# A change to a kernel

A Trainium2 kernel in raw Bass. Each change is traced through the code before it is run; then its result is given, and at the end why.

## The inputs

From the reference program:

~~~python
D_MODEL = 2048
BATCH = 1
SEQ = 256
DEPTH = 1
DEC_BATCH = 8
DEC_SEQ = 4
PAST_LEN = 2048
PAGE_SIZE = 128
MIX_A = D_MODEL // 2
MIX_B = D_MODEL - MIX_A
A_HEAD = 64
A_HEADS = MIX_A // A_HEAD
A_DECAY_RANK = 64
A_ICL_RANK = 64
A_GATE_RANK = 128
A_GN_EPS = A_HEAD * 1e-5
B_HEADS = 4
B_DV = MIX_B // B_HEADS
B_DQK = B_DV // 2
B_CONV = 4
B_CHUNK = 64
PEER_HEADS = 8
PEER_NKEYS = 128
PEER_NEXP = PEER_NKEYS * PEER_NKEYS
PEER_DKEY = 256
PEER_TOPK = 16
PEER_BLOCK = 128
NORM_EPS = 1e-6
A_SHIFT_COLS = 3 * MIX_A + A_DECAY_RANK + A_ICL_RANK + A_GATE_RANK
B_QK_COLS = 2 * B_HEADS * B_DQK
B_REST_COLS = 2 * MIX_B + 2 * B_HEADS
N_IN = A_SHIFT_COLS + B_QK_COLS + B_REST_COLS
A_SPLITS = (MIX_A, 2 * MIX_A, 3 * MIX_A, 3 * MIX_A + A_DECAY_RANK, 3 * MIX_A + A_DECAY_RANK + A_ICL_RANK)
B_SPLITS = (MIX_B, 2 * MIX_B, 2 * MIX_B + B_HEADS)
kernel_name = 'hybrid_rwkv7_mlstm_peer_step'
~~~

The reference program's inputs, by name, type and shape:

~~~text
x_prompt: float32 [1, 256, 2048]
x_sample: float32 [8, 4, 2048]
c_prompt: float32 [1, 2048]
c_sample: float32 [8, 2048]
state_rwkv_shift: float32 [1, 8, 3328]
state_rwkv_wkv: float32 [1, 8, 16, 64, 64]
state_mlstm_conv: float32 [1, 8, 3, 1024]
state_mlstm_C: float32 [1, 8, 4, 128, 256]
state_mlstm_n: float32 [1, 8, 4, 128]
state_mlstm_m: float32 [1, 8, 4]
w_ada: float32 [1, 2048, 12288]
b_ada: float32 [1, 12288]
norm_mix_g: float32 [1, 2048]
w_in: float32 [1, 2048, 6408]
a_mu: float32 [1, 3328]
a_w0: float32 [1, 1024]
a_w2: float32 [1, 64, 1024]
a_a0: float32 [1, 1024]
a_a2: float32 [1, 64, 1024]
a_g2: float32 [1, 128, 1024]
a_kk: float32 [1, 1024]
a_ka: float32 [1, 1024]
a_rk: float32 [1, 16, 64]
a_lnw: float32 [1, 1024]
a_lnb: float32 [1, 1024]
b_conv_w: float32 [1, 4, 1024]
b_conv_b: float32 [1, 1024]
b_ig_bias: float32 [1, 4]
b_fg_bias: float32 [1, 4]
b_norm_g: float32 [1, 1024]
w_out: float32 [1, 2048, 2048]
norm_ffn_g: float32 [1, 2048]
peer_wq: float32 [1, 2048, 2048]
peer_keys: float32 [1, 2, 8, 128, 128]
peer_u: float32 [1, 16384, 2048]
peer_v: float32 [1, 16384, 2048]
w_ada_final: float32 [2048, 4096]
b_ada_final: float32 [4096]
norm_final_g: float32 [2048]
~~~

## The kernel

This version passes the check below. Parts that the changes do not touch are left out, as marked.

~~~python
import math
from contextlib import ExitStack
import numpy as np
import concourse.bass as bass
from concourse import mybir
F32 = mybir.dt.float32
F32R = mybir.dt.float32r
U32 = mybir.dt.uint32
ALU = mybir.AluOpType
ACT = mybir.ActivationFunctionType
AX = mybir.AxisListType
P = 128
D = 2048
KT = D // P
TP, NB, TS = 256, 8, 4
SM = NB * TS
N = TP + SM
NS = NB + 1
MIX = D // 2
MT = MIX // P
AH, AHD = 16, 64
SHIFT = 3 * MIX + 256
AT = SHIFT // P
BH, DQK, DV = 4, 128, 256
# ... lines 25 to 30 left out
def columns(sizes):
    at, out = 0, {}
    for name, n in sizes:
        out[name] = (at, n)
        at += n
    return out, at
CST0, CST0_N = columns([("ident", P), ("ones", P), ("iota", P)])
LEVELS = 7
CST1, CST1_N = columns([
    ("blk", P), ("level", LEVELS * P), ("strict", P), ("incl", P), ("slevel", 2 * SM), ("sstrict", SM), ("sincl", SM),
    ("seq", NB), ("wreset", N), ("breset", N), ("mreset", N), ("sel", BH * P), ("fold", 16), ("seqcol", NB * SM)])
PRM, PRM_N = columns([
    ("mu", AT), ("w0", MT), ("a0", MT), ("kk", MT), ("ka", MT), ("rk", MT), ("lnw", MT), ("lnb", MT),
    ("convw", CONV * MT), ("convb", MT), ("bnorm", MT), ("gmix", KT), ("gffn", KT), ("gfin", KT),
    ("bada", 8 * KT), ("gatebias", 1), ("eps", 1), ("gneps", 1), ("zero", 1)])
ARENA = 53208
RING_SLOTS = 4
M_CST0 = 0
M_MODS = M_CST0 + CST0_N
M_PRM = M_MODS + 8 * KT * NS
M_RING = (M_PRM + PRM_N + 7) // 8 * 8
# ... lines 52 to 58 stand in the diff
M_YMIX = M_ADAS + D
M_H = M_YMIX + KT * N
M_Q = M_H + KT * N
QUARTER = NK // 4
M_HI2 = M_BASE
M_H2 = M_HI2 + 2 * D
# ... lines 65 to 113 left out
    def link(self, ins):
        self.n = self.n + 1
        ins.then_inc(self.sem, 1)
        self.eng.wait_ge(self.sem, self.n)
def build(nc, T):
    ctx = ExitStack()
    with ctx:
        kept = ctx.enter_context(nc.sbuf_tensor("kept", [P, M_BASE], F32))
        staged = ctx.enter_context(nc.sbuf_tensor("staged", [P, ARENA - M_BASE], F32))
        ps = [ctx.enter_context(nc.psum_tensor(f"bank{i}", [P, 512], F32)) for i in range(8)]
        sems = {}
        def S(name):
            if name not in sems:
                sems[name] = ctx.enter_context(nc.semaphore(name))
            return sems[name]
        def words(at, *dims, rows=P, first=0):
            mem, at = (kept, at) if at < M_BASE else (staged, at - M_BASE)
            v = mem[first:first + rows, at:at + math.prod(dims)]
            if len(dims) > 1:
                names = "abcd"[:len(dims)]
                v = v.rearrange(f"p ({' '.join(names)}) -> p {' '.join(names)}", **dict(zip(names[1:], dims[1:])))
            return v
        def cst0(name, rows=P):
# ... lines 137 to 139 left out
        def prm(name, i=None, n=1, rows=P, first=0):
            at, size = PRM[name]
            return words(M_PRM + at + (i or 0), n if i is not None else size, rows=rows, first=first)
        def aux(name, *dims, rows=P):
            return words(M_AUX + AUX[name][0], *(dims or (AUX[name][1],)), rows=rows)
        def over(v, axis, n):
            v = v.unsqueeze(axis)
            return v.broadcast_to([n if i == axis else d for i, d in enumerate(v.shape)])
        ident, ones, iota = cst0("ident"), cst0("ones"), cst0("iota")
        blk = cst1("blk")
        mods = words(M_MODS, 8, KT, NS)
        SH_A, SC_A, G_A, SH_C, SC_C, G_C, SH_F, SC_F = range(8)
# ... lines 152 to 155 left out
        hT = words(M_H, KT, N)
        xT = words(M_Q, KT, N)
        xsq = words(M_Q + KT * N, KT, N)
        rms = words(M_Q + 2 * KT * N, 2, N)
        gain = words(M_Q + 2 * KT * N + 2 * N, KT, NS)
# ... lines 161 to 164 left out
        ZQS = ZQW + 5
        zq = words(q0, 2, ZQS)
        conv = words(q0 + 2 * ZQS, 2, ZQS)
# ... lines 168 to 177 left out
        q4 = q3 + MT * NS * 3 + AT * NS + NS
        ZXW = TP + 1 + NB * 5
# ... lines 180 to 192 left out
        DW = TP + P + SM
        dd = words(q0, 2, DW)
        qw = words(q0 + 2 * DW, 2, SM)
        assert 2 * DW + 2 * SM <= 4 * ZQS
# ... lines 197 to 203 stand in the diff
        q10 = q8 + 2 * N + BH * NS
        cring = words(M_H, 2, NB, DV)
        za = ARENA - (2 * MT + 2) * N
        assert q10 <= za, (q10, za)
# ... lines 208 to 224 left out
        cen_s = words(m2 + 3 * MT * CH, MT, NB)
        m3 = m2 + 3 * MT * CH + MT * NB
# ... lines 227 to 232 left out
        gram = words(M_H, HG, 4, L)
        Ti = words(m1 + flat, HG, L)
        Tt = words(m1 + flat + HG * L, HG, L)
        X = words(M_AUX + AUX["w2"][0], HG, L)
# ... lines 237 to 243 stand in the diff
        Ti_s = words(m1 + flat, HG, SM, rows=SM)
        Tt_s = words(m1 + flat + HG * L, HG, SM, rows=SM)
        X_s = words(M_AUX + AUX["w2"][0], HG, SM, rows=SM)
        masked_s = words(M_AUX + AUX["a2"][0], HG, SM, rows=SM)
        W_s = words(M_AUX + AUX["a2"][0], HW, rows=SM)
        SA_s = words(M_AUX + AUX["a2"][0] + HW, HW, rows=SM)
        wkv_s = words(M_Q, MT, NB, AHD)
        bk_s = words(m3 + 2 * MT * AHD, HW, rows=2 * SM)
        bk_rows = [words(m3 + 2 * MT * AHD, HW, rows=SM, first=SM * q) for q in range(2)]
        sam = words(M_Q + MT * NB * AHD, 4, NB, AHD, rows=2 * SM)
        sam_rows = [words(M_Q + MT * NB * AHD, 4, NB, AHD, rows=SM, first=SM * q) for q in range(2)]
# ... lines 255 to 291 left out
        gain3 = words(M_ACTS + 2 * KT * N + 2 * N, KT, NS)
# ... lines 293 to 301 left out
        ring_lo = parts("ring_lo", M_RING, RING_SLOTS, D)
        hi_front = [parts("hi_front0", M_ADAS, D), parts("hi_front1", q5, D)]
        hi_peer = parts("hi_peer", M_HI2, 2, D)
        h_hi, h_lo = parts("h_hi", q5 + D, KT, N), parts("h_lo", M_H, KT, N)
        assert q5 + D + KT * N <= za
        y_hi, y_lo = parts("y_hi", m_yhi, KT, N), parts("y_lo", M_YMIX, KT, N)
        h2_hi, h2_lo = parts("h2_hi", M_H2HI, KT, N), parts("h2_lo", M_H2, KT, N)
        act_hi, act_lo = parts("act_hi", M_VACT, 2, 2, N), parts("act_lo", M_VACT + 4 * N, 2, 2, N)
# ... lines 310 to 319 stand in the diff
        SEG = QUARTER
        segments = [("u", 0), ("u", 1), ("v", 0), ("u", 2), ("v", 1), ("u", 3), ("v", 2), ("v", 3)]
        n_end = n_p + len(segments) * SEG
        landed = [S(f"slot{i}_landed") for i in range(RING_SLOTS)]
        used = S("weights_used")
# ... lines 325 to 331 stand in the diff
        def hi_slot(n):
            return hi_front[n % 2] if n < n_ada1 else hi_peer[:, n % 2]
        class Inverse:
            def __init__(self, it):
# ... lines 336 to 341 left out
                self.t_sum = (4 * (LEVELS - 2) + 2) * prompt + sample
                self.t_added = (4 * (LEVELS - 1) + 2) * prompt + 3 * sample
            def each(self, eng, middle, last):
                if self.levels > 2:
# ... lines 346 to 352 stand in the diff
            def load(n, src, i=0, wait=True):
                if wait:
                    sp.wait_ge(used, i * RING_SLOTS + (n - RING_SLOTS + 1))
                sp.dma_start(ring[n % RING_SLOTS], src).then_inc(landed[n % RING_SLOTS], 16)
            def ada(j):
                part = ada_order[j]
                w, at = (T["w_ada"], part * D) if part < 6 else (T["w_adaf"], (part - 6) * D)
                for kt in range(KT):
                    n = (n_ada0 + j * KT if j < 2 else n_ada1 + (j - 2) * KT) + kt
                    load(n, w[kt * P:(kt + 1) * P, at:at + D], wait=n >= RING_SLOTS)
            def tiles(n, src, count, at=0):
                with sp.Fori(0, count // RING_SLOTS) as i:
                    for j in range(RING_SLOTS):
                        load(n + j, src[bass.ds(i * RING_SLOTS + (at + j), 1)].rearrange("o p c -> (o p) c"), i)
            def load_gates(q, i, slot):
                sp.wait_ge(S("gates_applied"), i * 2 + (8 * (q - 1) + slot + 1))
                at = bass.ds(i * (2 * CHUNK * QUARTER) + slot * CHUNK * QUARTER, CHUNK * QUARTER)
# ... lines 370 to 379 stand in the diff
            tiles(n_q, T["w_q"], KT)
            v_dram = T["peer_v"].rearrange("(a b) d -> b a d", b=NK)
            for s, (what, q) in enumerate(segments):
                n0 = n_p + s * SEG
# ... lines 384 to 386 left out
                if what == "u" and q < 2:
                    tiles(n0, T["peer_u"], SEG, q * QUARTER)
                elif what == "u":
                    with sp.Fori(0, SEG // 8) as i:
                        for j in range(8):
                            load(n0 + j, T["peer_u"][bass.ds(i * 8 + (q * QUARTER + j), 1)].rearrange("o p c -> (o p) c"),
# ... lines 393 to 395 left out
                else:
                    for half in range(2):
                        with sp.Fori(0, SEG // 16) as i:
                            for j in range(8):
                                n = n0 + half * SEG // 2 + j
                                src = v_dram[bass.ds(i * 16 + (q * QUARTER + 2 * j), 2), :,
                                             half * D // 2:(half + 1) * D // 2]
                                sp.wait_ge(used, i * 8 + (n - RING_SLOTS + 1))
# ... lines 404 to 407 left out
            for half in range(2):
                sp.wait_ge(S("y_done"), half + 1)
                sp.wait_ge(S("y_done_act"), half + 1)
                sp.dma_start(T["y"][:, half * 8:(half + 1) * 8], yn[:, half * 8:(half + 1) * 8]).then_inc(S("y_stored"), 16)
            sp.wait_ge(S("y_stored"), 32)
        @block.gpsimd
        def _(pool):
            for name, count in (("z_free", 2), ("zq_free", 2), ("zx_free", 2), ("out_free", 2), ("q_free", 2),
# ... lines 416 to 421 stand in the diff
                pool.dma_start(T["c_p"][h], c_out[:, h % 2]).then_inc(S(f"cp_stored{h % 2}"), 16)
            def lo(n, i=0):
                for c in range(2):
                    cols = slice(c * D // 2, (c + 1) * D // 2)
                    pool.wait_ge(S("hi_ready"), i * 8 + (2 * dense_index(n) + c + 1))
                    pool.tensor_tensor(ring_lo[:, n % RING_SLOTS, cols], ring[n % RING_SLOTS][:, cols],
                                       hi_slot(n)[:, cols].bitcast(F32), ALU.subtract).then_inc(S("lo_ready"), 1)
            def lo_tiles(n, count):
                with pool.Fori(0, count // RING_SLOTS) as i:
# ... lines 431 to 439 stand in the diff
                pool.dma_start(cring[:, h % 2], T["c0"][h]).then_inc(S(f"c_landed{h % 2}"), 16)
                if h >= 1:
                    store_c(h - 1)
                if h == 1:
                    pool.dma_start(T["m_all"], mo).then_inc(S("small_stored"), 16)
                    pool.dma_start(T["conv_all"], cvo).then_inc(S("small_stored"), 16)
                    pool.dma_start(T["shift_all"], sho).then_inc(S("small_stored"), 16)
            store_c(BH - 1)
            pool.wait_ge(S("c_new"), BH)
            pool.dma_start(T["n_all"], n_out).then_inc(S("small_stored"), 16)
# ... lines 450 to 454 left out
            pool.dma_start(T["wkv_p"], state).then_inc(S("wkv_stored"), 16)
            pool.dma_start(wkv_s, T["wkv0"]).then_inc(S("wkv_landed"), 16)
            pool.wait_ge(S("wkv_new"), MT)
            pool.dma_start(T["wkv_s"], wkv_s).then_inc(S("wkv_stored"), 16)
            pool.wait_ge(S("wkv_stored"), 32)
            pool.wait_ge(S("gated"), MT)
            pool.dma_start(x1, T["x"]).then_inc(S("x_again"), 16)
            pool.dma_start(keys, T["keys"]).then_inc(S("keys_landed"), 16)
# ... lines 463 to 466 left out
        def _(pe):
            def matmul(out, lhsT, rhs, start=True, stop=True):
                return pe.matmul(out, lhsT, rhs, start=start, stop=stop)
            def turn(out, in_):
                return pe.transpose(out, in_, ident[0:in_.shape[0], 0:in_.shape[0]])
            def norm_sum(sq, first, bank, parts, step=0):
                for kt in range(parts):
                    if kt == 0 or step:
                        pe.wait_ge(S("squares"), first + kt * step)
# ... lines 476 to 482 left out
            def ada_quarter(j, quarter):
                if quarter == 0 and j > 0:
                    if j != 2:
                        ada_turn(j - 1)
                    pe.wait_ge(S("mods_raw"), j)
                for kt in range(4 * quarter, 4 * quarter + 4):
# ... lines 489 to 494 left out
                    mm.then_inc(used, 1)
# ... lines 496 to 499 left out
            def dense(n, hi, lo, i, bank, split=None):
                w_hi, w_lo = hi_slot(n), ring_lo[:, n % RING_SLOTS]
                for kt in range(KT):
                    if kt % 8 == 0:
                        pe.wait_ge(S("lo_ready"), i * 8 + (2 * dense_index(n) + kt // 8 + 1))
                        if split:
                            pe.wait_ge(S("act_split"), 2 * split - 1 + kt // 8)
                    cols = slice(kt * P, (kt + 1) * P)
                    for e, (w, a) in enumerate(((w_hi, hi), (w_hi, lo), (w_lo, hi))):
                        mm = matmul(ps[bank][:, 0:N], w[:, cols], a[:, kt, :], kt == 0 and e == 0,
                                    kt == KT - 1 and e == 2)
                mm.then_inc(used, 1)
# ... lines 512 to 517 left out
            for q in range(4):
                ada_quarter(0, q)
            pe.wait_ge(S("const_in"), 48)
            norm_sum(xsq, 1, 0, KT)
# ... lines 522 to 546 stand in the diff
                if u >= 2:
                    pe.wait_ge(S("bc_done"), u - 1)
                matmul(ps[2 + u % 2][:, 0:N], cst1("sel", BH, P, rows=BH)[:, h, :],
                       row["em" if q else "mx"]).then_inc(S("bc_ready"), 1)
# ... lines 551 to 571 left out
            for h in range(BH):
# ... lines 573 to 605 left out
                for u in range(NS):
                    if u >= 3 or h > 0:
                        pe.wait_ge(S("upd_used"), h * NS + u - 2)
# ... lines 609 to 615 left out
                pe.wait_ge(S("upd_used"), (h + 1) * NS)
# ... lines 617 to 625 left out
            def head_sums(src, ready, made, taken):
                pe.wait_ge(S(ready), 1)
# ... lines 628 to 769 left out
            for f in range(MT):
# ... lines 771 to 774 left out
                matmul(ps[f % 2][:, 0:N], blk, tn[:, f % 2, :]).then_inc(S("var_sum"), 1)
                matmul(ps[2 + f % 2][:, 0:N], aux("g2")[:, f * P:(f + 1) * P], low[:, 1, :]).then_inc(S("gate_sum"), 1)
# ... lines 777 to 809 left out
            def u_segment(s, q):
                n0 = n_p + s * SEG
# ... lines 812 to 817 left out
            def v_tile(n, i, first, last, taken):
# ... lines 819 to 832 left out
                mm.then_inc(used, 1)
            def v_segment(s, q):
                n0 = n_p + s * SEG
# ... lines 836 to 862 left out
        def _(act):
            chain = Chain(act, S("act_step"))
            eps = prm("eps", 0)
            def activate(out, in_, func, **kw):
                return act.activation(out, in_, func, **kw)
            def copy(out, in_):
                return act.activation(out, in_, ACT.Copy)
            def root(out, in_, scale, bias):
                return act.activation(out, in_, ACT.Sqrt, bias=bias, scale=scale)
            def norm_root(roots, c, bank):
                act.wait_ge(S("square_sum"), c)
                root(roots[:, 0, :], ps[bank][:, 0:N], 1.0 / D, eps).then_inc(S("norm_root"), 1)
            def affine(dst, gains, shift, c, half, done):
                act.wait_ge(S("xn_ready"), 2 * (c - 1) + half + 1)
                for kt in range(half * 8 + 1, half * 8 + 8, 2):
                    ins = activate(dst[:, kt, 0:TP], dst[:, kt, 0:TP], ACT.Identity, bias=mods[:, shift, kt, 0:1],
                                   scale=gains[:, kt, 0:1])
                ins.then_inc(done, 1)
            def affine_split(dst, dst_hi, gains, shift, c):
                for half in range(2):
                    affine(dst, gains, shift, c, half, S("h_ready_act"))
                    for ready in ("h_ready", "h_ready_act"):
                        act.wait_ge(S(ready), 2 * (c - 1) + half + 1)
                    split_hi(dst, dst_hi, half)
            def ada_take(j):
                act.wait_ge(used, (n_ada0 + (j + 1) * KT) if j < 2 else (n_ada1 + (j - 1) * KT))
# ... lines 889 to 891 left out
            def ada_store(j):
                act.wait_ge(S("ada_turned"), j + 1)
                copy(mods[:, ada_order[j]].rearrange("p k s -> p (k s)"), ps[4][:, 0:KT * NS]).then_inc(S("mods_raw"), 1)
# ... lines 895 to 902 left out
            def hi(n, i=0):
                act.wait_ge(landed[n % RING_SLOTS], (i + (n // RING_SLOTS + 1)) * 16)
                if n >= n_z + 2:
                    act.wait_ge(used, i * 4 + (n - 1))
                for c in range(2):
                    cols = slice(c * D // 2, (c + 1) * D // 2)
                    copy(hi_slot(n)[:, cols], ring[n % RING_SLOTS][:, cols]).then_inc(S("hi_ready"), 1)
            def split_hi(src, dst, half):
                copy(dst[:, half * 8:(half + 1) * 8], src[:, half * 8:(half + 1) * 8]).then_inc(S("act_hi"), 1)
            act.dma_start(craw, T["c"]).then_inc(S("cond_in"), 16)
            act.dma_start(words(M_PRM, PRM_N), T["prm"]).then_inc(S("const_in"), 16)
            act.dma_start(words(M_CST0, CST0_N), T["cst0"]).then_inc(S("const_in"), 16)
# ... lines 915 to 925 stand in the diff
            act.wait_ge(S("x_in"), 32)
            for kt in range(KT):
                ins = activate(xsq[:, kt, :], xT[:, kt, :], ACT.Square)
            ins.then_inc(S("squares"), 1)
            ada_take(0)
            norm_root(rms, 1, 0)
            ada_store(0)
            ada_take(1)
# ... lines 934 to 948 stand in the diff
                    copy(zqs[:, j % 2, :, 0:3],
                         conv0[:, bass.ds(i * 4 + j, 1)].rearrange("p o b t -> p (o b) t")).then_inc(S("zq_full"), 1)
                    act.wait_ge(S("conv_ready"), i * 4 + (j + 1))
# ... lines 952 to 964 stand in the diff
            chain.link(activate(row["t"], row["t"], ACT.Exp, scale=-1.0))
            activate(row["t"], row["t"], ACT.Ln, bias=ones[0:BH, 0:1]).then_inc(S("row_ln"), 1)
            act.wait_ge(S("row_done"), 1)
            activate(row["em"], row["m"], ACT.Exp, scale=-1.0)
            activate(row["ws"], row["ws"], ACT.Exp)
            activate(row["wi"][:, 0:SM], row["wi"][:, 0:SM], ACT.Exp).then_inc(S("row_exp"), 1)
# ... lines 971 to 979 stand in the diff
                src = shift0[:, n] if isinstance(i, int) else shift0[:, bass.ds(i * 4 + n, 1)].rearrange("p o b -> p (o b)")
                copy(zxs[:, j % 2, :, 0], src).then_inc(S("zx_full"), 1)
            with act.Fori(0, 6) as i:
# ... lines 983 to 986 left out
            act.wait_ge(S("zx_free"), AT + 2)
            activate(low[0:64, 0, :], low[0:64, 0, :], ACT.Tanh)
            activate(low[:, 1, :], low[:, 1, :], ACT.Sigmoid).then_inc(S("low_ready"), 1)
# ... lines 990 to 992 left out
            for h in range(BH):
                ada_more(1)
                act.wait_ge(S("d_ready"), h + 1)
                activate(dd[:, 0, 0:TP + P], dd[:, 0, 0:TP + P], ACT.Exp, scale=-1.0)
                activate(dd[0:SM, 0, TP + P:DW], dd[0:SM, 0, TP + P:DW], ACT.Exp, scale=-1.0).then_inc(S("d_exp"), 1)
                ada_more(1)
                act.wait_ge(S("num_used"), h + 1)
                activate(hsq, hh, ACT.Square).then_inc(S("hsq_ready"), 1)
# ... lines 1001 to 1008 left out
            for f in range(MT):
                for q, dst, bias in ((0, lg, "w0"), (1, B, "a0")):
                    act.wait_ge(S("low_sum"), 2 * f + q + 1)
                    activate(dst[:, f, :], ps[2 * q + f % 2][:, 0:N], ACT.Sigmoid, bias=prm(bias, f)).then_inc(S("low_used"), 1)
            ada_more(1)
            act.wait_ge(S("kk_ready"), 1)
            activate(bonus, kk, ACT.Square).then_inc(S("kksq_ready"), 1)
            for f in range(MT):
                act.wait_ge(S("kk_sum"), f + 1)
                root(bonus[:, f, :], ps[f % 4][:, 0:N], 1.0, prm("zero", 0)).then_inc(S("kk_root"), 1)
            act.wait_ge(S("logs_ready"), 1)
            activate(words(m2, 3 * MT * CH + MT * NB), words(m2, 3 * MT * CH + MT * NB), ACT.Exp)
            activate(t1, t1, ACT.Exp).then_inc(S("before_ready"), 1)
            act.wait_ge(S("a_done"), 1)
            chain.link(activate(t1, lg, ACT.Exp))
            activate(lg, lg, ACT.Exp, scale=-1.0).then_inc(S("decays_ready"), 1)
# ... lines 1025 to 1052 left out
            for f in range(MT):
# ... lines 1054 to 1056 left out
                activate(tn[:, f % 2, :], ymix[:, f, :], ACT.Square).then_inc(S("ysq_ready"), 1)
                act.wait_ge(S("var_sum"), f + 1)
                root(hrt[:, f % 2, :], ps[f % 2][:, 0:N], 1.0 / AHD, prm("gneps", 0)).then_inc(S("var_root"), 1)
# ... lines 1060 to 1066 left out
            with act.Fori(0, KT // 4) as i:
                for j in range(4):
                    act.wait_ge(used, i * 4 + (n_wo + j + 1))
# ... lines 1070 to 1072 left out
            with act.Fori(0, KT // 4) as i:
                for j in range(4):
                    act.wait_ge(used, i * 4 + (n_q + j + 1))
# ... lines 1076 to 1083 left out
            for s, (what, q) in enumerate(segments):
                n0 = n_p + s * SEG
                if s == 1:
                    act.wait_ge(S("gate_arg"), 1)
                    activate(best, best, ACT.Exp).then_inc(S("gate_exp"), 1)
                bodies = SEG // 4 - (s == len(segments) - 1)
                def tile(i, j, ahead=True):
                    act.wait_ge(used, i * 4 + (n0 + j + 1))
# ... lines 1092 to 1117 left out
            for kt in range(KT):
                act.wait_ge(S("out_taken"), 48 + kt + 1)
                activate(ysq[:, kt, :], xo[:, kt, :], ACT.Square).then_inc(S("squares"), 1)
            norm_root(rms3, 3, 0)
            for half in range(2):
                affine(yn, gain3, SH_F, 3, half, S("y_done_act"))
        @block.vector
        def _(dve):
# ... lines 1126 to 1128 left out
            stt = dve.scalar_tensor_tensor
            def ts(out, in_, s1, s2, op0, op1=None):
                if op1 is None:
                    return dve.tensor_scalar(out, in_, s1, None, op0)
                return dve.tensor_scalar(out, in_, s1, s2, op0, op1)
            def add_bias(first, count):
                m = mods[:, first:first + count].rearrange("p m k s -> p (m k) s")
                link(tt(m, m, over(prm("bada", first * KT, count * KT), 2, NS), ALU.add))
            def norm(src, dst, roots, gains, shift, scale, g, c, done):
                link(stt(out=gains, in0=mods[:, scale], scalar=1.0, in1=over(prm(g), 2, NS), op0=ALU.add, op1=ALU.mult))
                dve.wait_ge(S("norm_root"), c)
                link(dve.reciprocal(roots[:, 1, :], roots[:, 0, :]))
                for half in range(2):
                    kts = slice(half * 8, (half + 1) * 8)
                    tt(dst[:, kts], src[:, kts], over(roots[:, 1, :], 1, 8), ALU.mult).then_inc(S("xn_ready"), 1)
                    dve.wait_ge(S("xn_ready"), 2 * (c - 1) + half + 1)
                    for kt in range(half * 8, (half + 1) * 8, 2):
                        ts(dst[:, kt, 0:TP], dst[:, kt, 0:TP], gains[:, kt, 0:1], mods[:, shift, kt, 0:1], ALU.mult, ALU.add)
                    s_ = samp(dst[:, kts])
                    link(tt(s_, s_, over(gains[:, kts, 1:], 3, TS), ALU.mult))
                    tt(s_, s_, over(mods[:, shift, kts, 1:], 3, TS), ALU.add).then_inc(done, 1)
            def split_lo(src, hi, dst, c):
# ... lines 1151 to 1166 stand in the diff
            dve.wait_ge(S("pads_ready"), 2)
            for is_k in range(2):
                scale = 1.0 if is_k == 0 else DQK ** -0.5
                for j in range(4):
# ... lines 1171 to 1174 left out
                    wcol = [prm("convw", tap * MT + n) for tap in range(CONV)]
                    dve.tensor_copy(cvo[:, n], z[:, TP:TP + 7 * NS].rearrange("p (b t) -> p b t", t=7)[:, :, 0:3])
                    link(ts(conv[:, 0, 0:CW], z[:, 0:CW], wcol[0], prm("convb", n), ALU.mult, ALU.add))
                    for tap in range(1, CONV):
                        ins = stt(out=conv[:, 0, 0:CW], in0=z[:, tap:tap + CW], scalar=wcol[tap], in1=conv[:, 0, 0:CW],
                                  op0=ALU.mult, op1=ALU.add)
                        if tap < CONV - 1:
                            link(ins)
                    ins.then_inc(S("conv_ready"), 1)
                    dve.wait_ge(S("sig_ready"), n + 1)
                    stt(out=qk[:, n, 0:TP], in0=conv[:, 0, 0:TP], scalar=scale, in1=conv[:, 1, 0:TP], op0=ALU.mult, op1=ALU.mult)
# ... lines 1186 to 1191 stand in the diff
            dve.wait_ge(S("row_ln"), 1)
            link(stt(out=row["f"], in0=row["f"], scalar=0.0, in1=row["t"], op0=ALU.min, op1=ALU.subtract))
            link(dve.tensor_tensor_scan(row["b"], cst1("breset", rows=BH), row["f"], 0.0, ALU.mult, ALU.add))
            link(tt(row["g"], row["i"], row["b"], ALU.subtract))
            link(dve.tensor_copy(row["g2"], row["g"]))
            ts(row["g2"][:, 0:1], row["g"][:, 0:1], 0.0, None, ALU.max)
            link(tt(row["g2"][:, TP:N:TS], row["g"][:, TP:N:TS], aux("m0", rows=BH), ALU.max))
            link(dve.tensor_tensor_scan(row["mx"], cst1("mreset", rows=BH), row["g2"], 0.0, ALU.add, ALU.max))
            tt(row["m"], row["b"], row["mx"], ALU.add)
            ts(row["ws"][:, 0:TP], row["g"][:, 0:TP], row["mx"][:, TP - 1:TP], None, ALU.subtract)
            tt(samp(row["ws"]), samp(row["g"]), over(row["mx"][:, TP + 3:N:TS], 2, TS), ALU.subtract)
            link(tt(row["wi"][:, 0:SM].rearrange("p (b t) -> p b t", t=TS), over(aux("m0", rows=BH), 2, TS),
                    samp(row["mx"]), ALU.subtract))
            dve.tensor_copy(mo, row["m"][:, TP - 1:N:TS]).then_inc(S("row_done"), 1)
            zxs = zx[:, :, TP + 1:ZXW].rearrange("p s (b t) -> p s b t", t=5)
            zds = zd[:, 0, TP:ZXW - 1].rearrange("p (b t) -> p b t", t=5)
            def shift_z(i, j, n, dst, at):
# ... lines 1209 to 1251 left out
            n0 = aux("n0", BH, NB)
            for h in range(BH):
# ... lines 1254 to 1263 left out
                tt(kwm, over(ktok_s[:, h, :], 1, NB), over(cst1("seq", rows=SM), 2, P), ALU.mult).then_inc(S("kwm_ready"), 1)
# ... lines 1265 to 1276 left out
                tt(hh[:, 1, :], ps[2][:, 0:N], rec[:, 0, :], ALU.mult).then_inc(S("num_used"), 1)
                if h >= 2:
                    dve.wait_ge(S(f"cp_stored{h % 2}"), 16)
                for u in range(NS):
                    dve.wait_ge(S("upd_ready"), h * NS + u + 1)
# ... lines 1282 to 1292 left out
                dve.wait_ge(S("upd_used"), (h + 1) * NS)
# ... lines 1294 to 1306 left out
            tt(kk, k, over(prm("kk"), 2, N), ALU.mult).then_inc(S("kk_ready"), 1)
# ... lines 1308 to 1337 left out
            tt(bonus, bonus, over(prm("rk"), 2, N), ALU.mult).then_inc(S("rk_ready"), 1)
# ... lines 1339 to 1348 left out
            for it in range(2 * CH + 2):
# ... lines 1350 to 1380 left out
                def add_bank(dst, q, bank):
                    tt(dst[:, heads(q), :], dst[:, heads(q), :],
                       ps[bank][0:w, 0:inv.per * w].rearrange("p (h t) -> p h t", h=inv.per), ALU.add).then_inc(S("t_added"), 1)
# ... lines 1384 to 1395 left out
                for q in range(inv.halves):
                    tt(tt_[:, heads(q)], tt_[:, heads(q)], mk[:, heads(q)], ALU.add).then_inc(S("t_added"), 1)
# ... lines 1398 to 1402 left out
                if not sample:
# ... lines 1404 to 1407 left out
                    if c == 0:
                        link(tt(state[:, fs], src, fresh, ALU.mult))
                        tt(state_c[:, fs], state[:, fs], over(cen[:, 0, fs, 1], 2, AHD), ALU.mult).then_inc(S("state_step"), 1)
                    else:
# ... lines 1412 to 1414 left out
                        tt(state[:, fs], state[:, fs], tmp, ALU.add).then_inc(S("state_step"), 1)
                else:
                    dve.wait_ge(S("sa_copied"), it + 1)
                    for j in range(4):
# ... lines 1419 to 1431 left out
                        tt(s_f, s_f, over(cen_s[:, f, :], 2, AHD), ALU.mult).then_inc(S("wkv_new"), 1)
            for f in range(MT):
                dve.wait_ge(S("mean_sum"), f + 1)
                stt(out=ymix[:, f, :], in0=ps[f % 4][:, 0:N], scalar=-1.0 / AHD, in1=ymix[:, f, :], op0=ALU.mult,
                    op1=ALU.add).then_inc(S("centred"), 1)
# ... lines 1437 to 1451 left out
            dve.wait_ge(S("mods_raw"), 8)
# ... lines 1453 to 1457 left out
            with dve.Fori(0, KT // 4) as i:
                chain.n = i * 8 + base
                for j in range(4):
                    dve.wait_ge(used, i * 4 + (n_wo + j + 1))
# ... lines 1462 to 1465 left out
                    gated_add(ps[j % 2], at(x1), ga[:, 0:1], ga[:, 1:NS], xt_s).then_inc(S("out_free"), 1)
                    dve.wait_ge(S("out_free"), i * 4 + (j + 3))
                    link(tt(square, at(x1), at(x1), ALU.mult))
                    tt(sums, sums, square, ALU.add).then_inc(S("squares"), 1)
# ... lines 1470 to 1529 left out
            def hot_rows(i, j, e):
# ... lines 1531 to 1537 left out
                tt(hot2[:, e], over(iota, 1, HOT_TOKENS), over(i2, 2, NK), ALU.is_equal).then_inc(S("hot_ready"), 1)
# ... lines 1539 to 1552 left out
            def split_acts(n, q, at, i=0):
                dve.wait_ge(used, i * 4 + (n - 1))
# ... lines 1555 to 1558 left out
            def v_acts(s, q):
                n0 = n_p + s * SEG
                if s != 7:
                    split_acts(n0, q, 0)
                for half in range(2):
# ... lines 1564 to 1581 left out
                    for dt in range(8):
# ... lines 1583 to 1587 left out
                        else:
                            dve.wait_ge(used, n1 + SEG // 2)
# ... lines 1590 to 1621 left out
def tiled(w):
    c = w.shape[1] // P
    return np.ascontiguousarray(w.reshape(KT, P, c, P).transpose(2, 1, 0, 3)).reshape(c, P, D)
# ... lines 1625 to 1627 left out
def kernel(x_prompt, x_sample, c_prompt, c_sample, state_rwkv_shift, state_rwkv_wkv, state_mlstm_conv,
           state_mlstm_C, state_mlstm_n, state_mlstm_m, w_ada, b_ada, norm_mix_g, w_in, a_mu, a_w0, a_w2,
           a_a0, a_a2, a_g2, a_kk, a_ka, a_rk, a_lnw, a_lnb, b_conv_w, b_conv_b, b_ig_bias, b_fg_bias,
           b_norm_g, w_out, norm_ffn_g, peer_wq, peer_keys, peer_u, peer_v, w_ada_final, b_ada_final,
# ... lines 1632 to 1634 left out
    f = np.float32
    A = lambda a: np.asarray(a)
    c0, c1 = constants()
    prm = np.zeros((P, PRM_N), f)
    def vec(name, a):
        at, n = PRM[name]
        prm[:, at:at + n] = A(a).reshape(n, P).T
    for name, a in (("mu", a_mu), ("w0", a_w0), ("a0", a_a0), ("kk", a_kk), ("ka", a_ka), ("rk", a_rk), ("lnw", a_lnw),
                    ("lnb", a_lnb), ("convw", b_conv_w), ("convb", b_conv_b), ("bnorm", b_norm_g),
                    ("gmix", norm_mix_g), ("gffn", norm_ffn_g), ("gfin", norm_final_g)):
        vec(name, a)
    vec("bada", np.concatenate([A(b_ada)[0], A(b_ada_final)]))
    at = PRM["gatebias"][0]
    prm[0:BH, at] = A(b_ig_bias)[0]
    prm[32:32 + BH, at] = A(b_fg_bias)[0]
# ... lines 1650 to 1659 stand in the diff
    x = np.concatenate([A(x_prompt)[0], A(x_sample).reshape(SM, D)])
    c = np.concatenate([A(c_prompt), A(c_sample)])
# ... lines 1662 to 1668 stand in the diff
        "w2": w2, "a2": a2, "g2": A(a_g2)[0],
        "shift0": by_tile(A(state_rwkv_shift)[0]).reshape(P, -1),
        "conv0": A(state_mlstm_conv)[0].reshape(NB, 3, MT, P).transpose(3, 2, 0, 1).reshape(P, -1),
        "wkv0": A(state_rwkv_wkv)[0].reshape(NB, MT, 2, AHD, AHD).transpose(2, 4, 1, 0, 3).reshape(P, MT, NB, AHD),
        "c0": A(state_mlstm_C)[0].transpose(1, 2, 0, 3),
        "n0": A(state_mlstm_n)[0].transpose(2, 1, 0).reshape(P, -1),
        "m0": A(state_mlstm_m)[0].T,
    }
    nc = bacc.Bacc("TRN2", target_bir_lowering=False, num_devices=1)
    arrays, T = {}, {}
    for name, a in ins.items():
        arrays[f"in_{name}"] = np.ascontiguousarray(a)
        T[name] = nc.dram_tensor(f"in_{name}", a.shape, F32, kind="ExternalInput").ap()
    for name, shape in OUTS.items():
        T[name] = nc.dram_tensor(f"out_{name}", shape, F32, kind="ExternalOutput").ap()
    build(nc, T)
    res = run_bass_kernel_spmd(nc, [arrays], core_ids=[0]).results[0]
    o = {name: res[f"out_{name}"] for name in OUTS}
    y = o["y"].transpose(2, 1, 0).reshape(N, D)
    shift = o["shift_all"].transpose(2, 1, 0).reshape(NS, SHIFT)
    conv = o["conv_all"].transpose(2, 3, 1, 0).reshape(NS, 3, MIX)
# ... lines 1690 to 1696 left out
    return tuple(np.ascontiguousarray(a) for a in out)
~~~

## The check

Each version is built for the chip and then run in the instruction-level simulator with its race detector on. The run must end, and the outputs must be finite and agree with the reference within bounds. A version can fail by a data race, a semaphore race, a deadlock, NaN or inf, wrong values, a read of memory that it has not written, or a refusal by the build. The simulator fills memory that was never written with NaN and refuses most reads of bytes that still belong to an earlier tile. The race detector takes semaphore waits and drains, with what follows from them, as order. Queue order serves between TensorE's matmuls and transposes, except in the row-tile case below; on another engine it does not order a compute instruction's write after an earlier compute instruction's read, whatever the distance. It also counts as data races, when nothing orders them, two engines on one PSUM bank and 32-partition quadrant, reads included; two matmuls from different row tiles of one tiling mode into one bank and quadrant; and two Pool instructions in which different Q7 cores both read or both write the same 16 partitions, the cores being counted from each operand's start partition. A wait on an engine's compute instruction covers its earlier compute instructions. Most reads of SBUF or PSUM bytes last written under another tensor's name are refused, padding included.

## Change 1, to the kernel above

~~~diff
--- before.py
+++ after.py
@@ -52,7 +52,7 @@
 M_BASE = M_RING + RING_SLOTS * D
 M_CST1 = M_BASE
 M_SILC = M_CST1 + (CST1_N + 7) // 8 * 8
-AUX, AUX_N = columns([("n0", NB * BH), ("m0", NB), ("conv", MT * NB * 3), ("shift", AT * NB), ("wg", KT * 36),
+AUX, AUX_N = columns([("n0", NB * BH), ("m0", NB), ("conv", MT * NB * 3), ("shift", AT * NB), ("rows", KT * 36),
                       ("w2", MIX), ("a2", MIX), ("g2", MIX)])
 M_AUX = M_SILC + KT * 32
 M_ADAS = M_AUX + (AUX_N + 7) // 8 * 8
@@ -197,7 +197,7 @@
         kwm = words(q4, NB, P, rows=SM)
         assert NB * P <= 4 * (ZXW + 1)
         hsq = words(q2, 2, N)
-        hh = words(M_AUX + AUX["wg"][0], 2, N)
+        hh = words(M_AUX + AUX["rows"][0], 2, N)
         c_out = words(M_H + 2 * NB * DV, 2, DV)
         rec = words(q8, 2, N)
         n_out = words(q8 + 2 * N, BH, NS)
@@ -237,7 +237,7 @@
         masked = words(M_AUX + AUX["a2"][0], HG, L)
         W = words(M_AUX + AUX["a2"][0], HW)
         SA = words(M_AUX + AUX["a2"][0] + HW, HW)
-        tn = words(M_AUX + AUX["wg"][0], 2, N)
+        tn = words(M_AUX + AUX["rows"][0], 2, N)
         hrt = words(M_H, 2, N)
         gram_s = words(M_H, HG, 4, SM, rows=SM)
         azm = words(M_H + HG * 4 * SM, HG, NB, SM)
@@ -310,10 +310,10 @@
         def samp(v):
             names = " ".join("xyz"[:len(v.shape) - 2])
             return v[..., TP:N].rearrange(f"p {names} (b t) -> p {names} b t", t=TS)
-        ADA_TILES, Z_TILES = KT, 2 * AT - 2
+        ADA_TILES, Z_TILES = KT, 51
         n_ada0 = 0
         n_z = n_ada0 + 2 * ADA_TILES
-        n_ada1 = n_z + 50
+        n_ada1 = n_z + Z_TILES
         n_wo = n_ada1 + 6 * ADA_TILES
         n_q = n_wo + KT
         n_p = n_q + KT
@@ -325,7 +325,7 @@
         def arrived(eng, n, i=0):
             eng.wait_ge(landed[n % RING_SLOTS], (i + (n // RING_SLOTS + 1)) * 16)
         def dense_index(n):
-            return n - n_z if n < n_ada1 else n - n_wo + 50
+            return n - n_z if n < n_ada1 else n - n_wo + Z_TILES
         def acts_split_n(n):
             s = (n - n_p) // SEG
             return SEG * sum(what == "v" for what, _ in segments[:s]) + (n - n_p) % SEG
@@ -346,7 +346,7 @@
                     with eng.Fori(1, self.levels - 1) as i:
                         middle(i)
                 last(self.levels - 1)
-        ada_order = [SH_A, SC_A, G_A, SH_C, SC_C, G_C, SH_F, SC_F]
+        ada_order = [SC_A, SH_A, G_A, SH_C, SC_C, G_C, SH_F, SC_F]
         block = ctx.enter_context(nc.Block())
         @block.sync
         def _(sp):
@@ -370,10 +370,11 @@
                 sp.dma_start(gates_in[slot], gates_dram[q - 1][:, at]).then_inc(S(f"gates_in{slot}"), 16)
             for j in range(2):
                 ada(j)
-            tiles(n_z, T["w_in"], 24, AT)
-            tiles(n_z + 24, T["w_in"], 24)
+            load(n_z, T["w_in"][2 * AT - 2])
+            tiles(n_z + 1, T["w_in"], 24, AT)
+            tiles(n_z + 25, T["w_in"], 24)
             for j in range(2):
-                load(n_z + 48 + j, T["w_in"][24 + j])
+                load(n_z + 49 + j, T["w_in"][24 + j])
             for j in range(2, 8):
                 ada(j)
             tiles(n_wo, T["w_out"], KT)
@@ -416,6 +417,10 @@
                                 ("hot_done", 3), ("gelu_done", 4), ("gates_copied", 3), ("gates_stored0", 16),
                                 ("gates_stored1", 16), ("g_mul", 2), ("gates_applied", 2)):
                 pool.sem_inc(S(name), count)
+            for name, src, dst in (("n0", T["n0"], aux("n0")), ("m0", T["m0"], aux("m0", rows=BH)),
+                                   ("conv", T["conv0"], aux("conv")), ("shift", T["shift0"], aux("shift")),
+                                   ("w2", T["w2"], aux("w2")), ("a2", T["a2"], aux("a2")), ("g2", T["g2"], aux("g2"))):
+                pool.dma_start(dst, src).then_inc(S("aux_in"), 16)
             def store_c(h):
                 pool.wait_ge(S("c_new"), h + 1)
                 pool.dma_start(T["c_s"][h], cring[:, h % 2]).then_inc(S(f"c_stored{h % 2}"), 16)
@@ -431,9 +436,9 @@
                     for j in range(RING_SLOTS):
                         lo(n + j, i)
             lo_tiles(n_z, 48)
-            for j in range(48, 50):
+            for j in range(48, 51):
                 lo(n_z + j)
-            pool.wait_ge(used, n_z + 50)
+            pool.wait_ge(used, n_z + Z_TILES)
             for h in range(BH):
                 if h >= 2:
                     pool.wait_ge(S(f"c_stored{h % 2}"), 16)
@@ -522,25 +527,18 @@
             for q in range(4):
                 ada_quarter(1, q)
             ada_turn(1)
-            pe.wait_ge(S("aux_in"), 128)
-            wg = aux("wg", KT, 36)
-            for half in range(2):
-                pe.wait_ge(S("h_ready"), half + 1)
-                pe.wait_ge(S("h_ready_act"), half + 1)
-                for kt in range(half * 8, (half + 1) * 8):
-                    mm = matmul(ps[2][0:36, 0:N], wg[:, kt, :], hT[:, kt, :], kt == 0, kt == KT - 1)
-                mm.then_inc(S("gates_ready"), 1)
+            dense(n_z, h_hi, h_lo, 0, 2, 1)
             with pe.Fori(0, 6) as i:
                 for j in range(4):
                     pe.wait_ge(S("z_free"), i * 4 + (j + 1))
-                    dense(n_z + j, h_hi, h_lo, i, j % 2, 1)
+                    dense(n_z + 1 + j, h_hi, h_lo, i, j % 2, 1)
             with pe.Fori(0, 6) as i:
                 for j in range(4):
                     pe.wait_ge(S("z_free"), i * 4 + (24 + j + 1))
-                    dense(n_z + 24 + j, h_hi, h_lo, i, j % 2, 1)
+                    dense(n_z + 25 + j, h_hi, h_lo, i, j % 2, 1)
             for j in range(2):
                 pe.wait_ge(S("z_free"), 48 + j + 1)
-                dense(n_z + 48 + j, h_hi, h_lo, 0, j % 2, 1)
+                dense(n_z + 49 + j, h_hi, h_lo, 0, j % 2, 1)
             pe.wait_ge(S("row_exp"), 1)
             for u in range(2 * BH):
                 q, h = u // BH, u % BH
@@ -915,11 +913,6 @@
             act.dma_start(words(M_CST1, CST1_N), T["cst1"]).then_inc(S("const_in"), 16)
             for half in range(2):
                 act.dma_start(xT[:, half * 8:(half + 1) * 8], T["x"][:, half * 8:(half + 1) * 8]).then_inc(S("x_in"), 16)
-            for name, src, dst in (("n0", T["n0"], aux("n0")), ("m0", T["m0"], aux("m0", rows=BH)),
-                                   ("conv", T["conv0"], aux("conv")), ("shift", T["shift0"], aux("shift")),
-                                   ("wg", T["w_g"], aux("wg")), ("w2", T["w2"], aux("w2")), ("a2", T["a2"], aux("a2")),
-                                   ("g2", T["g2"], aux("g2"))):
-                act.dma_start(dst, src).then_inc(S("aux_in"), 16)
             act.wait_ge(S("cond_in"), 16)
             activate(csig, craw, ACT.Sigmoid).then_inc(S("cond_sig"), 1)
             act.wait_ge(S("const_in"), 48)
@@ -934,15 +927,24 @@
             ada_store(1)
             hi(n_z)
             hi(n_z + 1)
-            affine_split(hT, h_hi, gain, SH_A, 1)
-            act.wait_ge(S("aux_in"), 128)
+            act.wait_ge(S("shift_ready"), 1)
+            for half in range(2):
+                for kt in range(half * 8 + 1, half * 8 + 8, 2):
+                    ins = activate(hT[:, kt, 0:TP], hT[:, kt, 0:TP], ACT.Identity, bias=mods[:, SH_A, kt, 0:1])
+                ins.then_inc(S("h_ready_act"), 1)
+                for ready in ("h_ready", "h_ready_act"):
+                    act.wait_ge(S(ready), half + 1)
+                split_hi(hT, h_hi, half)
+            act.wait_ge(S("aux_in"), 112)
+            act.wait_ge(used, n_z + 1)
+            hi(n_z + 2)
             zqs = zq[:, :, TP + 3:ZQW].rearrange("p s (b t) -> p s b t", t=7)
             conv0 = aux("conv", MT, NB, 3)
             act.wait_ge(S("pads_ready"), 2)
             with act.Fori(0, 2) as i:
                 for j in range(4):
-                    act.wait_ge(used, i * 4 + (n_z + j + 1))
-                    hi(n_z + j + 2, i)
+                    act.wait_ge(used, i * 4 + (n_z + 1 + j + 1))
+                    hi(n_z + 1 + j + 2, i)
                     act.wait_ge(S("zq_free"), i * 4 + (j + 1))
                     copy(zq[:, j % 2, 3:TP + 3], ps[j % 2][:, 0:TP])
                     copy(zqs[:, j % 2, :, 3:7], ps[j % 2][:, TP:N].rearrange("p (b t) -> p b t", t=TS)).then_inc(S("z_free"), 1)
@@ -952,13 +954,13 @@
                     activate(conv[:, 1, 0:TP + 56], conv[:, 0, 0:TP + 56], ACT.Sigmoid).then_inc(S("sig_ready"), 1)
             with act.Fori(0, 2) as i:
                 for j in range(4):
-                    act.wait_ge(used, i * 4 + (n_z + 8 + j + 1))
-                    hi(n_z + 8 + j + 2, i)
+                    act.wait_ge(used, i * 4 + (n_z + 9 + j + 1))
+                    hi(n_z + 9 + j + 2, i)
                     copy(bv[:, bass.ds(i * 4 + j, 1)].rearrange("p o n -> p (o n)"), ps[j % 2][:, 0:N]).then_inc(S("z_free"), 1)
             with act.Fori(0, 2) as i:
                 for j in range(4):
-                    act.wait_ge(used, i * 4 + (n_z + 16 + j + 1))
-                    hi(n_z + 16 + j + 2, i)
+                    act.wait_ge(used, i * 4 + (n_z + 17 + j + 1))
+                    hi(n_z + 17 + j + 2, i)
                     activate(ymix[:, bass.ds(i * 4 + (MT + j), 1)].rearrange("p o n -> p (o n)"), ps[j % 2][:, 0:N],
                              ACT.Sigmoid).then_inc(S("z_free"), 1)
             act.wait_ge(S("row_abs"), 1)
@@ -971,9 +973,9 @@
             zxs = zx[:, :, TP + 1:ZXW].rearrange("p s (b t) -> p s b t", t=5)
             shift0 = aux("shift", AT, NB)
             def take_z(i, j, n):
-                act.wait_ge(used, i * 4 + (n_z + 24 + n + 1))
+                act.wait_ge(used, i * 4 + (n_z + 25 + n + 1))
                 if n < 24:
-                    hi(n_z + 24 + n + 2, i)
+                    hi(n_z + 25 + n + 2, i)
                 act.wait_ge(S("zx_free"), i * 4 + (n + 1))
                 copy(zx[:, j % 2, 1:TP + 1], ps[j % 2][:, 0:TP])
                 copy(zxs[:, j % 2, :, 1:5], ps[j % 2][:, TP:N].rearrange("p (b t) -> p b t", t=TS)).then_inc(S("z_free"), 1)
@@ -1151,16 +1153,34 @@
                 for half in range(2):
                     kts = slice(half * 8, (half + 1) * 8)
                     dve.wait_ge(S("act_hi"), 2 * (c - 1) + half + 1)
-                    if c == 1:
-                        dve.wait_ge(S("gates_ready"), half + 1)
                     tt(dst[:, kts], src[:, kts], hi[:, kts].bitcast(F32), ALU.subtract).then_inc(S("act_split"), 1)
             dve.wait_ge(S("cond_sig"), 1)
             link(dve.memset(silc, 0.0))
             tt(silc[:, :, 0:NS], craw, csig, ALU.mult).then_inc(S("cond_ready"), 1)
+            dve.wait_ge(S("norm_root"), 1)
+            link(dve.reciprocal(rms[:, 1, :], rms[:, 0, :]))
+            for half in range(2):
+                kts = slice(half * 8, (half + 1) * 8)
+                ins = tt(hT[:, kts], xT[:, kts], over(rms[:, 1, :], 1, 8), ALU.mult)
+            link(ins)
+            dve.wait_ge(S("mods_raw"), 1)
+            add_bias(SC_A, 1)
+            link(stt(out=gain, in0=mods[:, SC_A], scalar=1.0, in1=over(prm("gmix"), 2, NS), op0=ALU.add, op1=ALU.mult))
+            for kt in range(KT):
+                ts(hT[:, kt, 0:TP], hT[:, kt, 0:TP], gain[:, kt, 0:1], None, ALU.mult)
+            link(tt(samp(hT), samp(hT), over(gain[:, :, 1:], 3, TS), ALU.mult))
             dve.wait_ge(S("mods_raw"), 2)
-            add_bias(0, 2)
-            norm(xT, hT, rms, gain, SH_A, SC_A, "gmix", 1, S("h_ready"))
+            m = mods[:, SH_A]
+            tt(m, m, over(prm("bada", SH_A * KT, KT), 2, NS), ALU.add).then_inc(S("shift_ready"), 1)
+            dve.wait_ge(S("shift_ready"), 1)
+            for half in range(2):
+                kts = slice(half * 8, (half + 1) * 8)
+                for kt in range(half * 8, (half + 1) * 8, 2):
+                    ts(hT[:, kt, 0:TP], hT[:, kt, 0:TP], mods[:, SH_A, kt, 0:1], None, ALU.add)
+                s_ = samp(hT[:, kts])
+                tt(s_, s_, over(mods[:, SH_A, kts, 1:], 3, TS), ALU.add).then_inc(S("h_ready"), 1)
             split_lo(hT, h_hi, h_lo, 1)
+            dve.wait_ge(used, n_z)
             dve.memset(zq, 0.0).then_inc(S("pads_ready"), 1)
             dve.memset(zx, 0.0).then_inc(S("pads_ready"), 1)
             CW = TP + 56
@@ -1186,6 +1206,7 @@
                     c4 = [conv[:, e, TP + 3:TP + 3 + 56].rearrange("p (b t) -> p b t", t=7)[:, :, 0:TS] for e in range(2)]
                     stt(out=qk[:, n, TP:N].rearrange("p (b t) -> p b t", t=TS), in0=c4[0], scalar=scale, in1=c4[1],
                         op0=ALU.mult, op1=ALU.mult).then_inc(S("zq_free"), 1)
+            dve.wait_ge(used, n_z + 1)
             ts(row["i"], ps[2][0:BH, 0:N], prm("gatebias", 0, rows=BH), None, ALU.add)
             link(ts(row["f"], ps[2][32:32 + BH, 0:N], prm("gatebias", 0, rows=BH, first=32), None, ALU.add))
             stt(out=row["t"], in0=row["f"], scalar=-1.0, in1=row["f"], op0=ALU.mult, op1=ALU.max).then_inc(S("row_abs"), 1)
@@ -1650,10 +1671,10 @@
     prm[:, PRM["eps"][0]] = 1e-6
     prm[:, PRM["gneps"][0]] = AHD * 1e-5
     w_in0 = A(w_in)[0]
-    w_g = np.zeros((P, KT, 36), f)
-    gates = w_in0[:, 6400:6408].reshape(KT, P, 2 * BH).transpose(1, 0, 2)
-    w_g[:, :, 0:BH] = gates[:, :, 0:BH]
-    w_g[:, :, 32:36] = gates[:, :, BH:]
+    w_z = np.zeros((D, 51 * P), f)
+    w_z[:, 0:6400] = w_in0[:, 0:6400]
+    w_z[:, 6400:6400 + BH] = w_in0[:, 6400:6400 + BH]
+    w_z[:, 6432:6432 + BH] = w_in0[:, 6400 + BH:6408]
     w2, a2 = np.zeros((P, MIX), f), np.zeros((P, MIX), f)
     w2[0:64] = A(a_w2)[0]
     a2[64:128] = A(a_a2)[0]
@@ -1662,7 +1683,7 @@
     u = A(peer_u)[0].reshape(NK, NK, KT, P)
     ins = {
         "x": by_tile(x), "c": by_tile(c), "prm": prm, "cst0": c0, "cst1": c1,
-        "w_ada": A(w_ada)[0], "w_adaf": A(w_ada_final), "w_in": tiled(w_in0[:, 0:6400]), "w_g": w_g.reshape(P, -1),
+        "w_ada": A(w_ada)[0], "w_adaf": A(w_ada_final), "w_in": tiled(w_z),
         "w_out": tiled(A(w_out)[0]), "w_q": tiled(A(peer_wq)[0]),
         "peer_u": np.ascontiguousarray(u.transpose(1, 3, 2, 0)).reshape(NK, P, D), "peer_v": A(peer_v)[0],
         "keys": A(peer_keys)[0].transpose(3, 0, 1, 2).reshape(P, 2 * PH, NK),
~~~

### Trace

1. The diff, hunk by hunk.
- AUX field "wg" becomes "rows", same size KT*36. hh and tn move to that name at the same address.
- Z_TILES becomes 51. n_ada1 and dense_index use it.
- ada_order swaps its first two parts.
- Sync loads w_in tile 50 first, then 24, 24 and 2 tiles.
- Pool takes over the aux DMAs, seven of them. lo runs to 51 tiles and the wait becomes `used` n_z + Z_TILES.
- PE drops the wg matmuls with their aux_in 128, h_ready and gates_ready traffic. It adds dense(n_z) into bank 2 and shifts the other dense calls by 1.
- ACT drops the aux DMAs and the first affine_split, adds its own shift loop on shift_ready, and adds hi(n_z + 2). The hi and used indices shift by 1.
- DVE replaces add_bias(0, 2) and norm(..., 1, ...) with open code. It adds a `used` wait before the pads and another before the gate rows.
- Host: w_g gives way to w_z of 51 tiles.

2. Tile numbers. AT = 3328/128 = 26, so 2*AT - 2 = 50. Tile 50 holds columns 6400..6527, and w_z has 51*128 = 6528 columns. Gates i go to columns 6400..6403 and f to 6432..6435, so bank 2 partitions 0..3 and 32..35 match the reads `ps[2][0:BH]` and `ps[2][32:32 + BH]`. The other columns are zeros. n_z = 32, n_ada1 = 83, n_wo = 179, n_q = 195, n_p = 211.

3. Does the ring still line up? load(32) waits used >= 29 and goes to slot 0. tiles(33, ..., 24, 26) at i=0 uses slots 1,2,3,0 with used >= 30..33. At i=5, j=3, n is 56 in effect, with used >= 53. tiles(57) follows, then 81 and 82, giving 51 loads. `landed` for n=33, i=0 is (0+8+1)*16 = 144, the ninth load of slot 1. The ring counts close.

4. hi order: hi(32), hi(33), then used >= 33 and hi(34), then the loop gives hi(35 + j). In the middle, i=1, j=0 of the second loop has used >= 4+41+1 = 46 and hi(43+4=47). At take_z n=23 the index is 32+25+25 = 82, the last tile. The rule `used >= n-1` frees hi_front[n % 2] each time. hi_ready reaches 102 before n_wo, where dense_index(179) = 51 expects 2*51 + 1 = 103 for its first half. It closes.

5. Pool lo: 48 tiles from 32, then 80, 81 and 82, with hi_ready up to 102. Each waits on ACT, and PE dense waits lo_ready 2*index + 1. dense(n_z) has split=1, so it waits act_split 1 and 2, which split_lo supplies. That cycle is open: ACT issued hi(n_z), hi(n_z+1) before its shift work, and DVE needs only act_hi.

6. Aux: seven DMAs give 112, and ACT waits 112. m0 is read by DVE only after row_ln from ACT, which follows that wait. `rows` is first used as hh, written before hsq reads it (the ordering lines are unchanged). The PE loss of aux_in is covered for `sel`, which lives in cst1, and g2 is reached after ACT's low_ready.

7. Early hT. DVE now writes hT after norm_root 1. The product into hT is linked, then the gain multiply: per-kt `ts` on prompt columns, then a linked tt on sample columns. The link's wait covers the earlier ts ones. mods_raw 1 now means SC_A, since ada_order[0] = SC_A, and add_bias(SC_A, 1) is linked. After mods_raw 2, the SH_A bias add raises shift_ready. ACT waits shift_ready and adds the shift on odd kt, DVE on even kt and sample columns. These sets are disjoint. h_ready and h_ready_act each end at 2, as before. ACT's read of all hT in split_hi waits both. Values: xn*gain + shift, unchanged.

8. Bank 2: PE writes it in dense(n_z), and DVE reads it after used >= 33. The next visible use, `ps[2 + u % 2]`, waits row_exp, behind row_abs and so behind DVE's reads. Ordered. The added `used` n_z wait before the zq memset covers the ada matmuls.

9. What semaphore traffic left with norm(..., 1, ...)? The old body had `tt(dst[:, kts], ...).then_inc(S("xn_ready"), 1)` for two halves, so xn_ready reached 2. The new open code closes these two products with `link(ins)`: no xn_ready increment.

10. norm itself is unchanged and waits `dve.wait_ge(S("xn_ready"), 2 * (c - 1) + half + 1)`. For c = 2, half 0: before the change the count was 2, plus its own increment is 3, and the wait wants 3. Now the count is 0, plus 1 is 1, and the wait wants 3. The second increment of that call comes only after this wait, on the same in-order DVE stream, so it never passes. Pool's initial sem_inc list is wholly printed around the hunk (z_free, zq_free, zx_free, out_free, q_free, hot_done and so on) and has no xn_ready. No hunk changes c or adds xn_ready elsewhere.

11. The call for c = 2 is on a line left out, so the printed c = 3 serves as a check. ACT does `affine(yn, gain3, SH_F, 3, half, ...)`, waiting xn_ready >= 5 and 6. Two norm calls after the change can give at most 4 in all. Even if DVE got there, ACT would wait for ever, y_done_act would never be raised, and Sync would wait on it. Could an unseen line increment xn_ready? The counts 2*(c-1) + half + 1 fit exactly two increments per norm with c = 1 included, so an extra source would have loosened the passing version's waits.

12. Forecast: the index renumbering, aux move, bank 2 use and early hT all close. The removed pair of xn_ready increments does not: the second norm stalls at 1 against 3 on every schedule. No race, bad value or build refusal is seen before it. A hang in the FFN norm is expected.

Verdict before the run: it deadlocks (chance of passing: 4 in 100).

### Result

The version deadlocked.

~~~text
DeadlockException: Deadlock detected!
simulate(): machine quiescent with 57 timeline(s) still parked — deadlock:
  core 0 I-12458: parked on SemWait { wait: SyncWait { sync_type: semaphore, id: 234, ant_name: Some("xn_ready"), wait_mode: sem_ge_imm, wait_value: Some(3), wait_reg: None }, receive_overhead_ns: 8 }
  core 0 I-14835: parked on SemWait { wait: SyncWait { sync_type: semaphore, id: 234, ant_name: Some("xn_ready"), wait_mode: sem_ge_imm, wait_value: Some(3), wait_reg: None }, receive_overhead_ns: 7 }
[cut]
~~~

## Trying a fix

Steps 9 and 10 found it. The parked `xn_ready` wait for 3 is `2 * (c - 1) + half + 1` at c = 2, half 0, in `norm`; the second parked wait for 3 is likely ACT's `affine`. The message is cut. Restoring two increments also keeps c = 3's 5 and 6.

~~~diff
--- before.py
+++ after.py
@@ -1162,6 +1162,6 @@
             for half in range(2):
                 kts = slice(half * 8, (half + 1) * 8)
-                ins = tt(hT[:, kts], xT[:, kts], over(rms[:, 1, :], 1, 8), ALU.mult)
-            link(ins)
+                tt(hT[:, kts], xT[:, kts], over(rms[:, 1, :], 1, 8), ALU.mult).then_inc(S("xn_ready"), 1)
+            dve.wait_ge(S("xn_ready"), 2)
             dve.wait_ge(S("mods_raw"), 1)
             add_bias(SC_A, 1)
~~~

Both products again raise `xn_ready`, so the second norm starts at 2 and reaches 3 and 4, and the third reaches 5 and 6. The wait for 2 orders both products before the gain multiply, as the link did. One link fewer shifts the DVE chain count, harmless if `base` is taken from `chain.n`, which is likely. A fault hidden behind the stall, in the odd tile offsets or in buffers under the early `hT`, is the remaining risk. Chance of passing: 82 in 100.

The patched version passed the check.

The run confirms that with both `xn_ready` increments back every wait is met; the patched version was not run on a chip. The patch cures the fault. The wait for 2 takes over the ordering of the dropped `link(ins)`, so it adds no order and gives up no part of the change. That `base` follows `chain.n` rests on left-out lines; the pass supports it, since a `base` one too high would have left the next `link` waiting for a count that never comes.

## Why change 1 failed

The deciding rule comes from the code: a wait must be reachable by the increments that remain, and increments that stand behind the wait on the same in-order stream cannot help it. Before the change, the first `norm` call supplied the two counts that the term `2 * (c - 1)` takes for granted at every later call.

A chip would hang too: the Trainium skill's page on debugging hangs lists unsatisfiable semaphore waits as a usual cause. No run on a chip is shown here.

The trace in hindsight. The forecast was right, and steps 9 and 10 decided it; both hold. The second-norm call is on a left-out line, as step 11 says, and its case against an unseen increment was an inference; the parked value and the passing repair support it. Step 6 on the first write of hh, and step 8 on what the `used` wait before the zq memset covers, also rest partly on left-out lines. The patched version leaves those lines as they were and passes, which settles those doubts for the simulator. Step 11's later stall at the third norm was never reached.

To carry over. When a call to a shared helper is replaced by open code, list every semaphore the helper raised and recount every later wait on each of them, those whose values are computed from the call number included.
